# A change to a kernel

A Trainium2 kernel in Tile for eight cores. Each change is traced through the code before it is run; then its result is given, and at the end why.

## The inputs

From the reference program:

~~~python
D_MODEL = 1024
BATCH = 1
SEQ = 1024
DEPTH = 1
DEC_BATCH = 1
DEC_SEQ = 512
PAST_LEN = 128
MLA_HEADS = 4
MLA_NOPE = 128
MLA_ROPE = 64
MLA_VDIM = 128
MLA_Q_LORA = 256
MLA_KV_LORA = 128
MLA_WIDTH = MLA_HEADS * MLA_VDIM
MLA_SCALE = (MLA_NOPE + MLA_ROPE) ** -0.5
ROPE_BASE = 10000.0
Q_BLOCK = 128
POOL_WINDOWS = (2, 4, 8, 16)
POOL_GROUPS = len(POOL_WINDOWS)
POOL_WIDTH = D_MODEL // 4
POOL_GROUP_DIM = POOL_WIDTH // POOL_GROUPS
GLA_HEADS = 4
GLA_WIDTH = D_MODEL // 4
GLA_KEY = GLA_WIDTH // 2
GLA_DK = GLA_KEY // GLA_HEADS
GLA_DV = GLA_WIDTH // GLA_HEADS
GLA_GATE_RANK = 16
GLA_GATE_NORM = 16.0
GLA_CHUNK = 64
MIX_WIDTH = MLA_WIDTH + POOL_WIDTH + GLA_WIDTH
NORM_EPS = 1e-6
IN_SIZES = (MLA_Q_LORA, MLA_KV_LORA, MLA_ROPE, MLA_WIDTH,
            POOL_WIDTH, POOL_WIDTH,
            GLA_KEY, GLA_KEY, GLA_WIDTH, GLA_GATE_RANK, GLA_GATE_RANK, GLA_WIDTH)
IN_COLS = sum(IN_SIZES)
IN_SPLITS = tuple(int(v) for v in np.cumsum(IN_SIZES)[:-1])
def setup_float32(seed: int = 0) -> dict:
    key = jax.random.key(0)
    ks = jax.random.split(key, 20)
    f32 = jnp.float32
    def nrm(k, shape, fan_in):
        return jax.random.normal(k, shape, f32) * (fan_in ** -0.5)
    def gain(k, shape):
        return 1.0 + 0.02 * jax.random.normal(k, shape, f32)
    return {
        "x_prompt": jax.random.normal(ks[0], (BATCH, SEQ, D_MODEL), f32),
        "x_sample": jax.random.normal(ks[1], (DEC_BATCH, DEC_SEQ, D_MODEL), f32),
        "norm_g": gain(ks[2], (DEPTH, D_MODEL)),
        "w_in": nrm(ks[3], (DEPTH, D_MODEL, IN_COLS), D_MODEL),
        "q_norm_g": gain(ks[4], (DEPTH, MLA_Q_LORA)),
        "w_uq": nrm(ks[5], (DEPTH, MLA_Q_LORA, MLA_HEADS * (MLA_NOPE + MLA_ROPE)), MLA_Q_LORA),
        "kv_norm_g": gain(ks[6], (DEPTH, MLA_KV_LORA)),
        "w_ukv": nrm(ks[7], (DEPTH, MLA_KV_LORA, MLA_HEADS * (MLA_NOPE + MLA_VDIM)), MLA_KV_LORA),
        "w_pool": nrm(ks[8], (DEPTH, POOL_GROUPS, POOL_GROUP_DIM, POOL_GROUP_DIM), POOL_GROUP_DIM),
        "pool_scale": gain(ks[9], (DEPTH, POOL_WIDTH)),
        "gk_up_fwd": nrm(ks[10], (DEPTH, GLA_GATE_RANK, GLA_KEY), GLA_GATE_RANK),
        "gk_bias_fwd": 0.1 * jax.random.normal(ks[11], (DEPTH, GLA_KEY), f32),
        "gk_up_bwd": nrm(ks[12], (DEPTH, GLA_GATE_RANK, GLA_KEY), GLA_GATE_RANK),
        "gk_bias_bwd": 0.1 * jax.random.normal(ks[13], (DEPTH, GLA_KEY), f32),
        "gla_norm_g": gain(ks[14], (DEPTH, GLA_DV)),
        "w_out": nrm(ks[15], (DEPTH, MIX_WIDTH, D_MODEL), MIX_WIDTH),
        "final_norm_g": gain(ks[16], (D_MODEL,)),
    }
def setup_float32(seed=0):
    import zlib
    import numpy as np
    out = dict(_drawn_inputs(seed))
    spreads = {}
    factors = {'norm_g': 4.099,
     'q_norm_g': 34.569,
     'kv_norm_g': 31.957,
     'pool_scale': 85.51,
     'gk_up_fwd': 2.953,
     'gk_bias_fwd': 34.724,
     'gk_up_bwd': 2.968,
     'gk_bias_bwd': 35.704,
     'gla_norm_g': 200.0,
     'final_norm_g': 23.486}
    for name, (base, spread) in spreads.items():
        noise = np.random.default_rng([zlib.crc32(name.encode()), seed]).standard_normal(out[name].shape)
        drawn = base * np.exp(spread * noise) if base else spread * noise
        out[name] = __import__('jax').numpy.asarray(drawn.astype(out[name].dtype))
    for name, factor in factors.items():
        out[name] = (out[name] * factor).astype(out[name].dtype)
    return out
def setup_inputs():
    return {k: jnp.asarray(v).astype(jnp.bfloat16) for k, v in setup_float32(0).items()}
~~~

## The kernel

This version passes the check below. Parts that the changes do not touch are left out, as marked.

~~~python
import numpy as np
import ml_dtypes
from concourse import mybir
import concourse.bass as bass
import concourse.masks as masks
from concourse.libnrt import PhysicalAddress, get_dma_mask_from_physical, logical_to_physical_core_id
from concourse.kernels.custom_comms.operand import DstId, remote_transfer
A = mybir.AluOpType
F = mybir.ActivationFunctionType
X = mybir.AxisListType.X
EPS = 1e-6
WINDOWS = (2, 4, 8, 16)
LEVELS = (64, 32, 16, 8, 4, 2, 1)
NP, NS = 128, 64
NR = NP + NS
NA = NR + 32
MLA_SCALE = 192 ** -0.5
def input_shard_spec():
    return {}
def rope_np():
    inv = (1.0 / (10000.0 ** (np.arange(0, 64, 2, dtype=np.float32) / np.float32(64)))).astype(np.float32)
    c = np.zeros((8, 128, 2, NR), np.float32)
    for r in range(8):
        pos = np.concatenate([np.arange(NP) + NP * r, np.arange(NS) + NS * r]).astype(np.float32)
        ang = pos[None, :] * inv[:, None]
        co, si = np.cos(ang), np.sin(ang)
        c[r, :, 0] = np.concatenate([co, co, co, co], 0)
        c[r, :, 1] = np.concatenate([-si, si, -si, si], 0)
    return c
# ... lines 30 to 33 left out
        for base, n, S, cols in ((NP * r, NP, 1024, 0), (NS * r, NS, 512, NP)):
# ... lines 35 to 55 left out
def lvl_np():
    m = np.zeros((128, 6, 64), np.float32)
    j = np.arange(128)[:, None] % 32
    i = np.arange(64)[None, :] % 32
    for l, B in enumerate((16, 8, 4, 2, 1)):
        m[:, l] = ((j // (2 * B)) == (i // (2 * B))) & ((j // B) != (i // B))
    m[:, 5] = j == i
    return m.astype(ml_dtypes.bfloat16)
def comb_np():
    m = np.zeros((8, 128, 4, 9, 8), np.float32)
    for c in range(8):
        for s in range(8):
            for t in range(8):
                m[c, :, 0:2, s, t] = s < t < c
                m[c, :, 2:4, s, t] = c < t < s
            m[c, :, 0:2, 8, s] = s < c
            m[c, :, 2:4, 8, s] = s > c
    return m
def raw(ap, off, dims):
    return bass.AP(tensor=ap.tensor, offset=ap.offset + off, ap=[list(ap.ap[0])] + [list(d) for d in dims])
def kernel(tc, ins, outs):
    nc = tc.nc
    bf, f32 = mybir.dt.bfloat16, mybir.dt.float32
    V, S, G, PE, SY = nc.vector, nc.scalar, nc.gpsimd, nc.tensor, nc.sync
    W = ins["w_in"][0]
    groups = [list(range(8))]
    SYNC = mybir.DependencyInfo(mybir.DependencyClass.Sync, mybir.DependencyReason.DATA)
# ... lines 83 to 88 left out
    with tc.sbuf_pool(name="sb", bufs=1) as sb, tc.psum_pool(name="psa", bufs=4) as psa, tc.psum_pool(name="psb", bufs=1) as psb, tc.manual_schedule():
        cnt = [0]
        TAGS = {"wkr": ("wkr", 1), "cr": ("wkr", 1), "wA": ("wA", 1), "peX": ("wA", 1), "sq": ("sq", 2), "z": ("D", 2), "peP": ("pe", 2), "peS": ("pe", 2), "pTP": ("pT", 2), "pTS": ("pT", 2),
# ... lines 92 to 94 left out
        def T(shape, dt=bf, name=None):
            cnt[0] += 1
            if name in TAGS:
                tag, bufs = TAGS[name]
                return sb.tile(shape, dt, name=f"{name}{cnt[0]}", tag=tag, bufs=bufs)
            return sb.tile(shape, dt, name=f"{name or 't'}{cnt[0]}")
        def view(t, shape):
            n = int(np.prod(shape[1:]))
            ap = t[0:shape[0], 0:n]
            if len(shape) == 3:
                ap = ap.rearrange("p (a b) -> p a b", a=shape[1])
            elif len(shape) == 4:
                ap = ap.rearrange("p (a b c) -> p a b c", a=shape[1], b=shape[2])
            return ap
        def P1(shape, dt=f32):
            if dt == f32:
                return view(psa.tile([128, 512], f32, name="p1", tag="p1"), shape)
            return view(psa.tile([128, 1024], bf, name="p1b", tag="p1"), shape)
        big = [psb.tile([128, 2, 512], f32, name=f"big{i}") for i in range(2)]
        wA = T([128, 8, 448], name="wA")
        def load_wA(eng, q):
            eng.dma_start(out=wA[:, 4 * q:4 * q + 4, :], in_=W[512 * q:512 * q + 512, 0:448].rearrange("(k p) c -> p k c", p=128))
# ... lines 117 to 133 left out
        G.dma_start(out=prow2[0:2, :], in_=ins["pool_scale"][0].rearrange("(k p) -> k p", p=128))
        G.dma_start(out=prow2[2:3, 0:64], in_=ins["gla_norm_g"][:, :])
        G.dma_start(out=prow2[2:3, 64:128], in_=ins["gla_norm_g"][:, :])
        def wload(c0, c1, name):
            t = T([128, 8, c1 - c0], name=name)
            return t, SY.dma_start(out=t[:], in_=W[:, c0:c1].rearrange("(k p) c -> p k c", p=128))
        gat = [T([128, 7, 512], name="gat") for _ in range(3)]
# ... lines 141 to 164 left out
        def warm(n):
            spare = P1([128, 512])
            for _ in range(n):
                PE.matmul(spare, lhsT=zz[:, 0:128], rhs=zz[:], start=True, stop=True)
# ... lines 169 to 194 left out
        ys = [T([128, 512], name="ys") for _ in range(3)]
# ... lines 196 to 198 left out
        pair = T([128, 128], f32, name="pair")
        wo = T([128, 8, 1024], name="wo")
        wD = T([128, 8, 512], name="wD")
        wE = T([128, 8, 256], name="wE")
# ... lines 203 to 213 left out
        parh = T([128, 3], f32, name="parh")
        wukT = T([128, 4, 128], name="wukT")
        with tc.collective(replica_groups=groups, sems=6, shared_outs=[latP[:], latS[:], sta[:]] + [g[:] for g in gat]) as cc:
# ... lines 217 to 236 left out
            for q in range(4):
# ... lines 238 to 244 left out
                for kk in range(2):
                    k = q * 2 + kk
                    if q % 2:
                        S.activation(out=hT[:, k, 0:NR], in_=pt[:, kk, :], func=F.Copy, scale=par[:, k:k + 1])
                    else:
                        V.tensor_scalar(out=hT[:, k, 0:NR], in0=pt[:, kk, :], scalar1=par[:, k:k + 1], scalar2=None, op0=A.mult)
            pp2 = view(big[1][:, 1, 0:256].bitcast(bf), [128, 3])
            PE.transpose(pp2, prow2[:], idt[0:3, 0:3])
            V.tensor_scalar(out=parh[:], in0=pp2, scalar1=0.5, scalar2=None, op0=A.mult)
            def zT(out, w, c0, m):
                for k in range(8):
                    PE.matmul(out, lhsT=w[:, k, c0:c0 + m], rhs=hT[:, k, 0:NR], start=(k == 0), stop=(k == 7))
            def rows(dst, w, c0, lo, n):
                pv = P1([n, 256])
                for k in range(8):
                    PE.matmul(pv[:], lhsT=hT[:, k, lo:lo + n], rhs=w[:, k, c0:c0 + 256], start=(k == 0), stop=(k == 7))
                S.copy(out=dst[0:n], in_=pv[:])
            wkr = T([128, 8, 2, 128], name="wkr")
# ... lines 263 to 267 left out
            def rstd_from(ps, shape, name):
                l = T(shape, f32, name="ln")
                S.activation(out=l[:], in_=ps, func=F.Ln, bias=eps[:])
                r = T(shape, f32, name=name)
                S.activation(out=r[:], in_=l[:], func=F.Exp, scale=-0.5)
                return r
            pc = P1([128, NR])
            zT(pc[:], wA, 256, 128)
            csq = T([128, NR], name="csq")
            S.activation(out=csq[:], in_=pc[:], func=F.Square)
            pk = P1([128, 2, NR])
            for k in range(8):
                PE.matmul(pk[:, 0, :], lhsT=wkr[:, k, 0, :], rhs=hT[:, k, 0:NR], start=(k == 0), stop=(k == 7))
            pm = P1([128, 2, NR])
            PE.matmul(pm[:, 0, :], lhsT=ones_kv[:], rhs=csq[:], start=True, stop=True)
            for k in range(8):
# ... lines 284 to 286 left out
            sqh = T([32, 1024], name="sq")
            S.activation(out=sqh[:], in_=xh[:], func=F.Square, accum_out=ssh[:])
            S.activation(out=ssh[:], in_=ssh[:], func=F.Ln, scale=1.0 / 1024, bias=eps[0:32, :])
            rh = T([32, 1], f32, name="rh")
            S.activation(out=rh[:], in_=ssh[:], func=F.Exp, scale=-0.5)
            dih = T([32, 32], name="dih")
            tk = T([128, 2, NR], f32, name="tk")
            V.tensor_tensor(out=tk[:], in0=pk[:], in1=rope[:], op=A.mult)
            V.tensor_tensor(out=lat[:, 1, :], in0=tk[:, 0, :], in1=tk[:, 1, :], op=A.add)
            V.scalar_tensor_tensor(out=lat[:, 0, :], in0=pc[:], scalar=par[:, 10:11], in1=rkv[:], op0=A.mult, op1=A.mult)
            b1 = cc.remote_dma_broadcast_einops(latP[:], lat[:, :, 0:NP], remote_sem=cc.sems[0], repeat="R p a f -> S p a R f")
            cc.wait_inc(cc.sems[0], b1, acquire=[latP[:]])
            inc = cc.remote_dma_broadcast_einops(latS[:], lat[:, :, NP:NR], remote_sem=cc.sems[1], repeat="R p a f -> S p a R f")
            cc.wait_inc(cc.sems[1], inc, acquire=[latS[:]])
            V.tensor_copy(out=wC[0:1, 0, 0:1], in_=lat[0:1, 0, 0:1])
            SY.dma_start(out=wC[:], in_=W[:, 960:1472].rearrange("(k p) c -> p k c", p=128))
            SY.dma_start(out=ma[:], in_=ma_d[bass.ds(pid, 1)].rearrange("o p a t -> p (o a) t"))
            SY.dma_start(out=mb[:], in_=mb_d[bass.ds(pid, 1)].rearrange("o p a t -> p (o a) t"))
            for g in range(4):
                o = 64 * (g % 2)
                SY.dma_start(out=wp[o:o + 64, g // 2, o:o + 64], in_=ins["w_pool"][0, g])
            SY.dma_start(out=wD[:], in_=W[:, 448:960].rearrange("(k p) c -> p k c", p=128))
            SY.dma_start(out=wE[:], in_=W[:, 2016:2272].rearrange("(k p) c -> p k c", p=128))
            wqr = T([128, 2, 2, 256], name="wqr")
            for k in range(2):
# ... lines 312 to 316 left out
                G.tensor_copy(out=d1[:, :, 32:64], in_=src[:, :, 128:160])
            pq = P1([128, 2, NR])
            zT(pq[:, 0, :], wA, 0, 128)
            zT(pq[:, 1, :], wA, 128, 128)
            qsq = T([128, 2, NR], name="qsq")
            S.activation(out=qsq[:], in_=pq[:], func=F.Square)
            plr = big[0][0:32, 0, 0:NR]
            zT(plr, wB, 512, 32)
            lr = T([32, NR], name="lr")
            V.tensor_copy(out=lr[:], in_=plr)
# ... lines 327 to 334 left out
            for d in range(2):
                PE.matmul(pz[:, d, :], lhsT=up[:, 128 * d:128 * d + 128], rhs=lr[:], start=True, stop=True)
            pw = P1([128, 4, 128], bf)
            for h in range(4):
                PE.transpose(pw[:, h, :], wukv[:, h, 0:128], idt[:])
# ... lines 340 to 343 left out
            for d in range(2):
                S.activation(out=ab[:, d, :], in_=pz[:, d, :], func=F.Abs, bias=par[:, 11 + d:12 + d])
            zT(pqk[:, 1, :], wB, 128, 128)
            qlat = T([128, 4, NR], name="qlat")
            qn = T([128, 4, NR], name="qn")
            def q_nope(hp):
                pn = P1([128, 2, NR])
                for hh in range(2):
                    h = 2 * hp + hh
                    for k in range(2):
                        PE.matmul(pn[:, hh, :], lhsT=wuq[:, k, 192 * h:192 * h + 128], rhs=cq[:, k, :], start=(k == 0), stop=(k == 1))
                if hp:
                    V.tensor_copy(out=qn[:, 2:4, :], in_=pn[:])
                else:
                    S.copy(out=qn[:, 0:2, :], in_=pn[:])
            def q_rope(hp):
                pr = P1([128, 2, NR])
                for s in range(2):
                    for k in range(2):
                        PE.matmul(pr[:, s, :], lhsT=wqr[:, k, s, 128 * hp:128 * hp + 128], rhs=cq[:, k, :], start=(k == 0), stop=(k == 1))
                tq = T([128, 2, NR], f32, name="tq")
                V.tensor_tensor(out=tq[:], in0=pr[:], in1=rope[:], op=A.mult)
                for hh in range(2):
                    hs = slice(64 * hh, 64 * hh + 64)
                    G.tensor_tensor(out=qr[hs, 2 * hp + hh, :], in0=tq[hs, 0, :], in1=tq[hs, 1, :], op=A.add)
            def q_lat(hp):
                pl = P1([128, 2, NR])
                for hh in range(2):
                    PE.matmul(pl[:, hh, :], lhsT=wukT[:, 2 * hp + hh, :], rhs=qn[:, 2 * hp + hh, :], start=True, stop=True)
                S.copy(out=qlat[:, 2 * hp:2 * hp + 2, :], in_=pl[:])
            for d in range(2):
                V.tensor_scalar(out=nz[:, d, :], in0=pz[:, d, :], scalar1=par[:, 11 + d:12 + d], scalar2=-1.0, op0=A.add, op1=A.mult)
            q_nope(0)
            q_nope(1)
            q_rope(0)
            q_rope(1)
            S.activation(out=ab[:], in_=ab[:], func=F.Exp, scale=-1.0)
            S.activation(out=ab[:], in_=ab[:], func=F.Ln, bias=1.0)
            zT(pqk[:, 0, :], wB, 0, 128)
            q_lat(0)
            q_lat(1)
            V.scalar_tensor_tensor(out=Lg[:], in0=nz[:], scalar=0.0, in1=ab[:], op0=A.max, op1=A.add)
            V.tensor_tensor_scan(out=pln[:, 2, 1:NP], data0=onesr[:, 0:NP - 1], data1=Lg[:, 1, 0:NP - 1], initial=0.0, op0=A.mult, op1=A.add)
            V.tensor_tensor_scan(out=pln[:, 2, NP + 1:NR], data0=onesr[:, 0:NS - 1], data1=Lg[:, 1, NP:NR - 1], initial=0.0, op0=A.mult, op1=A.add)
            V.tensor_tensor_scan(out=pln[:, 0, 0:NP], data0=onesr[:, 0:NP], data1=Lg[:, 0, 0:NP], initial=0.0, op0=A.mult, op1=A.add)
            V.tensor_tensor_scan(out=pln[:, 0, NP:NR], data0=onesr[:, 0:NS], data1=Lg[:, 0, NP:NR], initial=0.0, op0=A.mult, op1=A.add)
            tot = T([128, 4], f32, name="tot")
            lastv = lambda ap: raw(ap, NP - 1, [[NS, 2]])
            ntot = T([128, 4], f32, name="ntot")
            V.tensor_copy(out=tot[:, 0:2], in_=lastv(pln[:, 0, :]))
            V.tensor_tensor(out=tot[:, 2:4], in0=lastv(pln[:, 2, :]), in1=lastv(Lg[:, 1, :]), op=A.add)
            V.tensor_scalar(out=ntot[:], in0=tot[:], scalar1=-1.0 / 16, scalar2=None, op0=A.mult)
            G.tensor_scalar(out=pln[:, 3, :], in0=pln[:, 0, :], scalar1=-1.0, scalar2=None, op0=A.mult)
            qk = T([128, 3, NR], name="qk")
            es = T([128, 4, NR], name="es")
            S.activation(out=qk[:, 1, :], in_=pqk[:, 1, :], func=F.Copy)
            S.activation(out=qk[:, 0, :], in_=pqk[:, 0, :], func=F.Copy, scale=32 ** -0.5)
            S.activation(out=qk[:, 2, :], in_=pqk[:, 0, :], func=F.Copy, scale=2 * 32 ** -0.5)
            S.preload_act_table_set("exp_and_others")
            ks = T([128, 2, NR], name="ks")
            uA = T([128, 256], name="uA")
            uB = T([96, 256], name="uB")
            kx = T([128, 2, 7, NR], name="kx")
            Ds = [T([128, 7, NR], f32, name="D") for _ in range(2)]
            def lev(y, ls):
                eng, D = (G, V)[1 - y], Ds[y]
                if 0 in ls and y:
                    eng.memset(D[:, 0, NP:NR], 0.0)
                base = pln[:, 2 * y, :]
                for l in ls:
                    B = LEVELS[l]
                    n = NP if B == 64 else NR
                    nb = n // (2 * B)
                    src = raw(base, 0, [[NR + B, 2], [2 * B, nb], [1, B]])
                    if y == 0:
                        mid = raw(base, B - 1, [[NR + 1, 2], [2 * B, nb], [0, B]])
                    else:
# ... lines 421 to 424 left out
            def levexp(y, a, b):
                S.activation(out=exs[y][:, a:b, :], in_=Ds[y][:, a:b, :], func=F.Exp, scale=1.0 / 16)
            def levmul(eng, y, a, b):
                eng.tensor_tensor(out=kx[:, y, a:b, :], in0=exs[y][:, a:b, :], in1=qk[:, 1 - y:2 - y, :].to_broadcast([128, b - a, NR]), op=A.mult)
            def state_rows():
                pkt = P1([128, 2, 2, 128], bf)
                for d in range(2):
                    PE.transpose(pkt[:, d, 0, :], ks[:, d, 0:NP], idt[:])
                    PE.transpose(pkt[0:64, d, 1, :], ks[:, d, NP:NR], idt[:])
                V.tensor_copy(out=ksrA[:], in_=pkt[:, :, 0, :])
                S.copy(out=ksrB[0:64], in_=pkt[0:64, :, 1, :])
            def state_send():
                pst = P1([128, 4, 64])
                for d in range(2):
                    for s in range(2):
# ... lines 440 to 442 left out
                V.tensor_copy(out=stt[:, 0:256].rearrange("p (a b) -> p a b", a=4), in_=pst[:])
                inc = cc.remote_dma_broadcast_einops(sta[:], stt[:], remote_sem=cc.sems[2], repeat="R p f -> S p R f")
                cc.wait_inc(cc.sems[2], inc, acquire=[sta[:]])
                V.tensor_copy(out=wo[0:1, 0, 0:1], in_=stt[0:1, 0:1])
                for k in range(0, 8, 2):
# ... lines 448 to 455 left out
            olT = T([128, 4, NR], name="olT")
            sg = T([128, 8, NR], name="sg")
            mix = T([128, 8, NR], name="mix")
            def keyrows(c, eng):
                pt = P1([128, 4, 128], bf)
                for j in range(4):
                    src = latSf[:, 128 * j:128 * j + 128] if c == 0 else latPf[:, 512 * (c - 1) + 128 * j:512 * (c - 1) + 128 * j + 128]
                    PE.transpose(pt[:, j, :], src, idt[:])
                if eng is S:
                    S.copy(out=cr[:, 4 * c:4 * c + 4, :], in_=pt[:])
                else:
                    V.tensor_copy(out=cr[:, 4 * c:4 * c + 4, :], in_=pt[:])
            peX = []
            def pe_tile(c0, n):
                if not peX:
                    peX.append(T([128, 3072], name="peX"))
                return peX[0][:, c0:c0 + n]
            class Soft:
                def __init__(self, ps, n, pe):
                    self.ps, self.n, self.pe = ps, n, pe
                    self.mx, self.nb, self.sm, self.rs = (T([128, 1], f32, name=x) for x in ("mx", "nb", "sm", "rs"))
                def max(self):
                    V.tensor_reduce(out=self.mx[:], in_=self.ps, axis=X, op=A.max)
                    V.tensor_scalar(out=self.nb[:], in0=self.mx[:], scalar1=-MLA_SCALE, scalar2=None, op0=A.mult)
                def exp(self):
                    S.activation(out=self.pe[:], in_=self.ps, func=F.Exp, scale=MLA_SCALE, bias=self.nb[:], accum_out=self.sm[:])
                def norm(self, eng):
                    V.reciprocal(out=self.rs[:], in_=self.sm[:])
                    eng.tensor_scalar(out=self.pe[:], in0=self.pe[:], scalar1=self.rs[:], scalar2=0.5, op0=A.mult, op1=A.mult)
            def head_scores(h):
                ps = big[h % 2]
                for n in range(2):
                    o = ps[:, n, :]
                    PE.matmul(o, lhsT=qlat[:, h, 0:NP], rhs=latPf[:, 512 * n:512 * n + 512], start=True, stop=False)
                    PE.matmul(o, lhsT=qr[:, h, 0:NP], rhs=krP[:, 512 * n:512 * n + 512], start=False, stop=True)
                return Soft(ps[:].rearrange("p a b -> p (a b)"), 1024, pe_tile(1024 * h - 2048, 1024) if h > 1 else T([128, 1024], name="peP")[:])
            def head_tr(sx, eng=None):
                pt = P1([128, 8, 128], bf)
                for j in range(8):
                    PE.transpose(pt[:, j, :], sx.pe[:, 128 * j:128 * j + 128], idt[:])
                pT = T([128, 8, 128], name="pTP")
                if eng is S:
                    S.copy(out=pT[:], in_=pt[:])
                else:
                    V.tensor_copy(out=pT[:], in_=pt[:])
                return pT
            def head_pv(h, pT):
                pol = P1([128, 128])
                for j in range(8):
                    PE.matmul(pol[:], lhsT=cr[:, 4 + j, :], rhs=pT[:, j, :], start=(j == 0), stop=(j == 7))
                S.copy(out=olT[:, h, 0:NP], in_=pol[:])
            def samp_scores(pair):
                ps = P1([128, 512])
                for st in range(2):
                    for hh in range(2):
                        h = 2 * pair + hh
                        PE.matmul(ps[64 * hh:64 * hh + 64, :], lhsT=(qr if st else qlat)[:, h, NP:NR], rhs=krS if st else latSf, start=(st == 0), stop=(st == 1),
                                  tile_position=(0, 64 * hh), skip_group_check=True)
                return Soft(ps[:], 512, pe_tile(2048 + 512 * pair, 512))
            def samp_tr(sx):
                pt = P1([128, 4, 128], bf)
                for j in range(4):
                    PE.transpose(pt[:, j, :], sx.pe[:, 128 * j:128 * j + 128], idt[:])
                pT = T([128, 4, 128], name="pTS")
                S.copy(out=pT[:], in_=pt[:])
                return pT
            def samp_pv(pair, pT):
                pol = P1([128, 128])
                for j in range(4):
                    PE.matmul(pol[:], lhsT=cr[:, j, :], rhs=pT[:, j, :], start=(j == 0), stop=(j == 3))
                S.copy(out=olT[:, 2 * pair:2 * pair + 2, NP:NR], in_=pol[:].rearrange("p (h t) -> p h t", h=2))
            def values(hp, lo, n):
                pov = P1([128, 2, n])
                for hh in range(2):
                    h = 2 * hp + hh
                    PE.matmul(pov[:, hh, :], lhsT=wukv[:, h, 128:256], rhs=olT[:, h, lo:lo + n], start=True, stop=True)
                V.tensor_tensor(out=mix[:, 2 * hp:2 * hp + 2, lo:lo + n], in0=pov[:], in1=sg[:, 2 * hp:2 * hp + 2, lo:lo + n], op=A.mult)
            def gate_mm(w, c0):
                pg = P1([128, 2, NR])
                zT(pg[:, 0, :], w, c0, 128)
                zT(pg[:, 1, :], w, c0 + 128, 128)
                return pg
            def gate_tanh(pg):
                th = T([128, 2, NR], name="th")
                S.activation(out=th[:], in_=pg[:], func=F.Tanh, scale=0.5)
                return th
            def gate_mul(i, pg, th):
                V.scalar_tensor_tensor(out=sg[:, 2 * i:2 * i + 2, :], in0=th[:], scalar=1.0, in1=pg[:], op0=A.add, op1=A.mult)
            hd = [head_scores(0)]
            rows(vA, wB, 256, 0, 128)
            rows(vB, wB, 256, 128, 64)
            hd[0].max()
            V.tensor_scalar(out=dih[:], in0=idt[0:32, 0:32], scalar1=rh[:], scalar2=None, op0=A.mult)
            V.tensor_scalar(out=pln[:, 1, :], in0=pln[:, 2, :], scalar1=-1.0, scalar2=None, op0=A.mult)
            V.memset(Ds[0][:, 0, NP:NR], 0.0)
            keyrows(1, S)
            hd.append(head_scores(1))
            lev(0, (0, 1, 2))
            hd[0].exp()
            S.activation(out=es[:, 1, :], in_=pln[:, 2, :], func=F.Exp, scale=-1.0 / 16)
            for i, (a, b) in enumerate(((0, NP), (NP, NR))):
                S.activation(out=es[:, 0, a:b], in_=pln[:, 0, a:b], func=F.Exp, scale=1.0 / 16, bias=ntot[:, i:i + 1])
            ph = P1([128, 8, 32])
            for k in range(8):
                PE.matmul(ph[:, k, :], lhsT=xh[:, k * 128:(k + 1) * 128], rhs=dih[:], start=True, stop=True)
            lev(1, range(0, 7))
            rows(uA, wC, 0, 0, 128)
            lev(0, (3, 4, 5, 6))
            hd.append(head_scores(2))
            hd[1].max()
            V.tensor_tensor(out=ks[:], in0=es[:, 0:2, :], in1=qk[:, 1:2, :].to_broadcast([128, 2, NR]), op=A.mult)
            V.tensor_tensor(out=hT[:, :, NR:NA], in0=ph[:], in1=par[:, 0:8].unsqueeze(2).to_broadcast([128, 8, 32]), op=A.mult)
            V.tensor_copy(out=stt[:, 256:260], in_=tot[:])
            V.tensor_tensor(out=stt[:, 260:264], in0=tot[:], in1=stt[:, 256:260], op=A.subtract)
            levexp(0, 0, 7)
            hd[1].exp()
            keyrows(2, S)
            state_rows()
            hd[2].max()
            rows(uB, wC, 0, 128, 96)
            state_send()
            levmul(G, 0, 4, 7)
            levmul(V, 0, 0, 4)
            hd[0].norm(G)
            hd.append(head_scores(3))
            levexp(1, 0, 7)
            hd[2].exp()
            hd[3].max()
            levmul(G, 1, 4, 7)
            levmul(V, 1, 0, 4)
            g2 = gate_mm(wC, 256)
            hd[3].exp()
            th2 = gate_tanh(g2)
            hd[1].norm(G)
            aP = T([128, 4, NP], name="aP")
            qs = T([128, 2, NR], name="qs")
            tT = T([128, 4, 8], f32, name="tTf")
            V.tensor_tensor(out=tT[:].rearrange("p s r -> p r s"), in0=sta[:, :, 256:260], in1=sta[:, :, 260:264], op=A.add)
            te = T([128, 4, 8, 8], f32, name="te")
            V.tensor_tensor(out=te[:], in0=comb[:, :, 0:8, :], in1=tT[:].unsqueeze(2).to_broadcast([128, 4, 8, 8]), op=A.mult)
            we = T([128, 4, 8], f32, name="we")
            V.tensor_reduce(out=we[:], in_=te[:], axis=X, op=A.add)
            gate_mul(2, g2, th2)
            S.activation(out=we[:], in_=we[:], func=F.Exp, scale=-1.0 / 16)
            wv = T([128, 8, 4], f32, name="wv")
            V.tensor_tensor(out=wv[:].rearrange("p r s -> p s r"), in0=we[:], in1=comb[:, :, 8, :], op=A.mult)
            pr8 = T([128, 8, 256], name="pr8")
            def weigh(eng, r0, r1):
                eng.tensor_tensor(out=pr8[:, r0:r1, :].rearrange("p r (a b) -> p r a b", a=4), in0=sta[:, r0:r1, 0:256].rearrange("p r (a b) -> p r a b", a=4),
                                  in1=wv[:, r0:r1, :].unsqueeze(3).to_broadcast([128, r1 - r0, 4, 64]), op=A.mult)
            weigh(G, 4, 8)
            weigh(V, 0, 4)
            def mini(h, c, m, blk, kap, qap):
                PE.matmul(big[h // 2][32 * blk:32 * blk + m, h % 2, c:c + m], lhsT=kap, rhs=qap, start=True, stop=True, tile_position=(32 * h, 32 * blk))
            RS = [slice(32 * h, 32 * h + 32) for h in range(4)]
            dg = [T([128, 2, 64], name="dg") for _ in range(2)]
            for hp in range(2):
                hset = (2 * hp, 2 * hp + 1)
                hs = slice(2 * hp, 2 * hp + 2)
                for b in range(2):
                    for h in hset:
# ... lines 617 to 622 left out
                for l in range(2, 8):
                    for blk in range(4):
                        for s in range(2):
# ... lines 626 to 629 left out
                            for h in hset:
                                if l < 7:
                                    mini(h, c, 32, blk, kx[RS[h], 0, l, t0:t0 + 32], kx[RS[h], 1, l, t0:t0 + 32])
                                else:
                                    mini(h, c, 32, blk, qk[RS[h], 1, t0:t0 + 32], qk[RS[h], 2, t0:t0 + 32])
            def diag(hp, l):
                V.copy_predicated(out=dg[hp][:], mask=lvl[:, l:l + 1, :].to_broadcast([128, 2, 64]).bitcast(mybir.dt.uint16),
                                  data=big[hp][:, :, 64 * l:64 * l + 64])
            def offdiag(hp):
                hs = slice(2 * hp, 2 * hp + 2)
                for b in range(2):
                    S.copy(out=aP[64 * b:64 * b + 64, hs, 64 - 64 * b:128 - 64 * b], in_=big[hp][64 * b:64 * b + 64, :, 384:448])
                for blk in range(4):
                    p = blk ^ 1
                    S.copy(out=aP[32 * blk:32 * blk + 32, hs, 32 * p:32 * p + 32], in_=big[hp][32 * blk:32 * blk + 32, :, 448:480])
                for blk in range(2):
                    p = blk ^ 1
                    S.copy(out=aS[32 * blk:32 * blk + 32, hs, 32 * p:32 * p + 32], in_=big[hp][32 * blk:32 * blk + 32, :, 480:512])
            def place(hp, eng):
                hs = slice(2 * hp, 2 * hp + 2)
                for blk in range(4):
                    eng.tensor_copy(out=aP[32 * blk:32 * blk + 32, hs, 32 * blk:32 * blk + 32], in_=dg[hp][32 * blk:32 * blk + 32, :, 0:32])
                for blk in range(2):
                    eng.tensor_copy(out=aS[32 * blk:32 * blk + 32, hs, 32 * blk:32 * blk + 32], in_=dg[hp][32 * blk:32 * blk + 32, :, 32:64])
            offdiag(0)
            offdiag(1)
            pT0 = head_tr(hd[0], S)
            g0 = gate_mm(wD, 0)
            th0 = gate_tanh(g0)
            S.activation(out=es[:, 2, :], in_=pln[:, 3, :], func=F.Exp, scale=1.0 / 16)
            for i, (a, b) in enumerate(((0, NP), (NP, NR))):
                S.activation(out=es[:, 3, a:b], in_=pln[:, 2, a:b], func=F.Exp, scale=1.0 / 16, bias=ntot[:, 2 + i:3 + i])
            for l in range(6):
                for hp in range(2):
                    diag(hp, l)
            pT1 = head_tr(hd[1], S)
            g3 = gate_mm(wE, 0)
            th3 = gate_tanh(g3)
            S.preload_act_table_set("natural_log_exp_and_others")
            place(0, G)
            place(1, V)
            gate_mul(0, g0, th0)
            V.tensor_tensor(out=qs[:], in0=es[:, 2:4, :], in1=qk[:, 0:1, :].to_broadcast([128, 2, NR]), op=A.mult)
            pin = P1([128, 4, 64])
            for r in range(8):
                PE.matmul(pin[:], lhsT=idt[:], rhs=pr8[:, r, :], start=(r == 0), stop=(r == 7))
            sin = T([128, 4, 64], name="sin")
            V.tensor_copy(out=sin[:], in_=pin[:])
            gate_mul(3, g3, th3)
            po = [view(big[i][:, 0, :], [128, NR]) for i in range(2)]
            REG = [(i, hh, s) for s in range(2) for i in range(2) for hh in range(2)]
            col = ((0, NP), (NP, NR))
            for i, hh, s in REG:
                a, b = col[s]
                h = 2 * i + hh
                PE.matmul(po[i][64 * hh:64 * hh + 64, a:b], lhsT=(vB if s else vA)[:, 64 * h:64 * h + 64], rhs=(aS if s else aP)[:, h, :],
                          start=(s == 0), stop=False, tile_position=(0, 64 * hh), skip_group_check=True)
            for d in range(2):
                for i, hh, s in REG:
                    a, b = col[s]
                    h = 2 * i + hh
                    hs = slice(32 * h, 32 * h + 32)
                    PE.matmul(po[i][64 * hh:64 * hh + 64, a:b], lhsT=sin[hs, 2 * d + s, :], rhs=qs[hs, d, a:b], start=False, stop=(d == 1 and s == 1),
                              tile_position=(32 * h, 64 * hh), skip_group_check=True)
            head_pv(0, pT0)
            osq = T([128, 2, NR], name="osq")
            for i in range(2):
                S.activation(out=osq[:, i, :], in_=po[i][:], func=F.Square)
            hd[2].norm(V)
            head_pv(1, pT1)
            pms = P1([128, 2, NR])
            for i in range(2):
                PE.matmul(pms[:, i, :], lhsT=ones_b[:], rhs=osq[:, i, :], start=True, stop=True)
            pT2 = head_tr(hd[2], V)
            ro = rstd_from(pms[:], [128, 2, NR], "ro")
            hd[3].norm(V)
            g1 = gate_mm(wD, 256)
            ppl = P1([128, 2, NR])
            for gp in range(2):
                for st in range(2):
                    for gg_ in range(2):
                        g = 2 * gp + gg_
                        o = ppl[64 * gg_:64 * gg_ + 64, gp, :]
                        if st == 0:
                            PE.matmul(o, lhsT=uB[:, 64 * g:64 * g + 64], rhs=mb[:, g, :], start=True, stop=False, tile_position=(0, 64 * gg_), skip_group_check=True)
                        else:
                            PE.matmul(o[:, 0:NP], lhsT=uA[:, 64 * g:64 * g + 64], rhs=ma[:, g, :], start=False, stop=True, tile_position=(0, 64 * gg_), skip_group_check=True)
            pld = T([128, 2, NR], name="pld")
            S.copy(out=pld[:], in_=ppl[:])
            pT3 = head_tr(hd[3], V)
            gg = T([128, 2, NR], f32, name="gg")
            V.tensor_tensor(out=gg[:], in0=ro[:], in1=sg[:, 6:8, :], op=A.mult)
            for i in range(2):
                V.scalar_tensor_tensor(out=mix[:, 6 + i, :], in0=po[i][:], scalar=parh[:, 2:3], in1=gg[:, i, :], op0=A.mult, op1=A.mult)
            th1 = gate_tanh(g1)
            S.preload_act_table_set("natural_log_exp_and_others")
            gate_mul(1, g1, th1)
            head_pv(2, pT2)
            py = P1([128, 2, NR])
            for i in range(2):
                PE.matmul(py[:, i, :], lhsT=wp[:, i, :], rhs=pld[:, i, :], start=True, stop=True)
            for i in range(2):
                V.scalar_tensor_tensor(out=mix[:, 4 + i, :], in0=py[:, i, :], scalar=parh[:, i:i + 1], in1=sg[:, 4 + i, :], op0=A.mult, op1=A.mult)
            head_pv(3, pT3)
            values(0, 0, NP)
            values(1, 0, NP)
            sS = [samp_scores(0)]
            sS[0].max()
            sS.append(samp_scores(1))
            sS[0].exp()
            sS[1].max()
            keyrows(0, S)
            sS[1].exp()
            sS[0].norm(V)
            sS[1].norm(V)
            def project(i):
                lo, x, y = 64 * i, (xa, xa, xbf)[i], ys[i]
                o = big[i][:, 1, :] if i < 2 else P1([128, 512])
                sel = idt[:, 64:128] if i == 1 else idt[:, 0:64]
                for c in range(2):
                    PE.matmul(o[64 * c:64 * c + 64, :], lhsT=sel, rhs=x[:, 512 * c:512 * c + 512], start=True, stop=False, tile_position=(0, 64 * c), skip_group_check=True)
                for k in (4, 5, 6, 7, 0, 1, 2, 3):
                    for c in range(2):
                        PE.matmul(o[64 * c:64 * c + 64, :], lhsT=mix[:, k, lo:lo + 64], rhs=wo[:, k, 512 * c:512 * c + 512], start=False, stop=(k == 3), tile_position=(0, 64 * c), skip_group_check=True)
                ss = T([128, 1], f32, name="sso")
                sq = T([128, 512], name="sq")
                S.activation(out=sq[:], in_=o, func=F.Square, accum_out=ss[:])
                z = T([128, 512], f32, name="z")
                V.tensor_tensor(out=z[:], in0=o, in1=fgS[:], op=A.mult)
                def fin():
                    ps = P1([128, 1])
                    PE.matmul(ps, lhsT=pair[:], rhs=ss[:], start=True, stop=True)
                    l = T([128, 1], f32, name="lo")
                    S.activation(out=l[:], in_=ps, func=F.Ln, scale=1.0 / 1024, bias=eps[:])
                    r = T([128, 1], f32, name="ro")
                    S.activation(out=r[:], in_=l[:], func=F.Exp, scale=-0.5)
                    V.tensor_scalar(out=y[:], in0=z[:], scalar1=r[:], scalar2=None, op0=A.mult)
                return fin
            def gather(parts):
                for arm in tc.SwitchCoreId([mybir.EngineType.Pool], n=256):
                    me = arm.logical % 8
                    d0 = logical_to_physical_core_id(arm.logical - me, arm.node_id_4, trn_type="TRN2")
                    m = get_dma_mask_from_physical(arm.pa.phys, d0)
                    eng = [e for e in range(16) if m >> e & 1][:8]
                    to = PhysicalAddress.from_phys(d0)
                    for src, dst, sem in parts:
                        if me:
                            cc.remote_dma_fused([remote_transfer(dst_ids=[DstId(rid=to.rid, pnc=to.pnc)], dma_engine_mask=sum(1 << e for e in eng),
                                                                 remote_sem=sem.sem, src=src, dst=dst[:, me - 1, :])])
                        else:
                            cc.wait_inc(sem, 56, acquire=[dst])
            def own(i):
                for c in range(2):
                    cs = slice(512 * c, 512 * c + 512)
                    SY.dma_start(out=outs[0][0, 64 * i:64 * i + 64, cs] if i < 2 else outs[1][0, 0:64, cs], in_=ys[i][64 * c:64 * c + 64, :])
            def others(i):
                for c in range(2):
                    cs = slice(512 * c, 512 * c + 512)
                    if i < 2:
                        o = outs[0][0, 128:1024, cs].rearrange("(r q p) c -> q p r c", q=2, p=64)[i]
                    else:
                        o = outs[1][0, 64:512, cs].rearrange("(r p) c -> p r c", p=64)
                    SY.dma_start(out=o, in_=gat[i][64 * c:64 * c + 64, :, :])
            fA = project(0)
            q0 = samp_tr(sS[0])
            fA()
            fB = project(1)
            gather([(ys[0][:], gat[0][:], cc.sems[3])])
            q1 = samp_tr(sS[1])
            samp_pv(0, q0)
            fB()
            gather([(ys[1][:], gat[1][:], cc.sems[4])])
            samp_pv(1, q1)
            values(0, NP, NS)
            values(1, NP, NS)
            fS = project(2)
            fS()
            gather([(ys[2][:], gat[2][:], cc.sems[5])])
            own(0)
            own(1)
            with tc.If(pid == 0):
                others(0)
            own(2)
            with tc.If(pid == 0):
                others(1)
                others(2)
~~~

## The check

Each version is built for the chip and then run in the instruction-level simulator with its race detector on. The run must end, and the outputs must be finite and agree with the reference within bounds. A version can fail by a data race, a semaphore race, a deadlock, NaN or inf, wrong values, a read of memory that it has not written, or a refusal by the build. The simulator fills memory that was never written with NaN and refuses most reads of bytes that still belong to an earlier tile. Tile gives a tile its slot at its first write; tiles of one tag take their slots in the order in which the code first writes them, while other ready work may be reordered; a deadlock over slots is found when the kernel is built. The race detector takes semaphore waits and drains, with what follows from them, as order. Queue order serves between TensorE's matmuls and transposes, except in the row-tile case below; on another engine it does not order a compute instruction's write after an earlier compute instruction's read, whatever the distance. It also counts as data races, when nothing orders them, two engines on one PSUM bank and 32-partition quadrant, reads included; two matmuls from different row tiles of one tiling mode into one bank and quadrant; and two Pool instructions in which different Q7 cores both read or both write the same 16 partitions, the cores being counted from each operand's start partition. A wait on an engine's compute instruction covers its earlier compute instructions. Most reads of SBUF or PSUM bytes last written under another tensor's name are refused, padding included.

## Change 1, to the kernel above

~~~diff
--- before.py
+++ after.py
@@ -399,7 +399,6 @@
             S.activation(out=qk[:, 1, :], in_=pqk[:, 1, :], func=F.Copy)
             S.activation(out=qk[:, 0, :], in_=pqk[:, 0, :], func=F.Copy, scale=32 ** -0.5)
             S.activation(out=qk[:, 2, :], in_=pqk[:, 0, :], func=F.Copy, scale=2 * 32 ** -0.5)
-            S.preload_act_table_set("exp_and_others")
             ks = T([128, 2, NR], name="ks")
             uA = T([128, 256], name="uA")
             uB = T([96, 256], name="uB")
@@ -530,17 +529,20 @@
                     h = 2 * hp + hh
                     PE.matmul(pov[:, hh, :], lhsT=wukv[:, h, 128:256], rhs=olT[:, h, lo:lo + n], start=True, stop=True)
                 V.tensor_tensor(out=mix[:, 2 * hp:2 * hp + 2, lo:lo + n], in0=pov[:], in1=sg[:, 2 * hp:2 * hp + 2, lo:lo + n], op=A.mult)
+            def gate_half(pg, i, w, c0):
+                zT(pg[:, i, :], w, c0 + 128 * i, 128)
             def gate_mm(w, c0):
                 pg = P1([128, 2, NR])
-                zT(pg[:, 0, :], w, c0, 128)
-                zT(pg[:, 1, :], w, c0 + 128, 128)
+                gate_half(pg, 0, w, c0)
+                gate_half(pg, 1, w, c0)
                 return pg
             def gate_tanh(pg):
-                th = T([128, 2, NR], name="th")
-                S.activation(out=th[:], in_=pg[:], func=F.Tanh, scale=0.5)
+                th = T([128, 2, NR], f32, name="th")
+                S.activation(out=th[:], in_=pg[:], func=F.Exp, scale=-1.0)
+                G.tensor_scalar(out=th[:], in0=th[:], scalar1=1.0, scalar2=-1.0, op0=A.add, op1=A.pow)
                 return th
             def gate_mul(i, pg, th):
-                V.scalar_tensor_tensor(out=sg[:, 2 * i:2 * i + 2, :], in0=th[:], scalar=1.0, in1=pg[:], op0=A.add, op1=A.mult)
+                V.scalar_tensor_tensor(out=sg[:, 2 * i:2 * i + 2, :], in0=th[:], scalar=2.0, in1=pg[:], op0=A.mult, op1=A.mult)
             hd = [head_scores(0)]
             rows(vA, wB, 256, 0, 128)
             rows(vB, wB, 256, 128, 64)
@@ -587,6 +589,8 @@
             hd[3].exp()
             th2 = gate_tanh(g2)
             hd[1].norm(G)
+            g0 = P1([128, 2, NR])
+            gate_half(g0, 0, wD, 0)
             aP = T([128, 4, NP], name="aP")
             qs = T([128, 2, NR], name="qs")
             tT = T([128, 4, 8], f32, name="tTf")
@@ -653,22 +657,23 @@
                     eng.tensor_copy(out=aS[32 * blk:32 * blk + 32, hs, 32 * blk:32 * blk + 32], in_=dg[hp][32 * blk:32 * blk + 32, :, 32:64])
             offdiag(0)
             offdiag(1)
+            gate_half(g0, 1, wD, 0)
+            th0 = gate_tanh(g0)
             pT0 = head_tr(hd[0], S)
-            g0 = gate_mm(wD, 0)
-            th0 = gate_tanh(g0)
+            for l in range(6):
+                for hp in range(2):
+                    diag(hp, l)
+                if l == 2:
+                    gate_mul(0, g0, th0)
+            hd[2].norm(G)
+            g3 = gate_mm(wE, 0)
             S.activation(out=es[:, 2, :], in_=pln[:, 3, :], func=F.Exp, scale=1.0 / 16)
             for i, (a, b) in enumerate(((0, NP), (NP, NR))):
                 S.activation(out=es[:, 3, a:b], in_=pln[:, 2, a:b], func=F.Exp, scale=1.0 / 16, bias=ntot[:, 2 + i:3 + i])
-            for l in range(6):
-                for hp in range(2):
-                    diag(hp, l)
+            th3 = gate_tanh(g3)
             pT1 = head_tr(hd[1], S)
-            g3 = gate_mm(wE, 0)
-            th3 = gate_tanh(g3)
-            S.preload_act_table_set("natural_log_exp_and_others")
             place(0, G)
             place(1, V)
-            gate_mul(0, g0, th0)
             V.tensor_tensor(out=qs[:], in0=es[:, 2:4, :], in1=qk[:, 0:1, :].to_broadcast([128, 2, NR]), op=A.mult)
             pin = P1([128, 4, 64])
             for r in range(8):
@@ -676,6 +681,8 @@
             sin = T([128, 4, 64], name="sin")
             V.tensor_copy(out=sin[:], in_=pin[:])
             gate_mul(3, g3, th3)
+            hd[3].norm(G)
+            head_pv(0, pT0)
             po = [view(big[i][:, 0, :], [128, NR]) for i in range(2)]
             REG = [(i, hh, s) for s in range(2) for i in range(2) for hh in range(2)]
             col = ((0, NP), (NP, NR))
@@ -691,19 +698,26 @@
                     hs = slice(32 * h, 32 * h + 32)
                     PE.matmul(po[i][64 * hh:64 * hh + 64, a:b], lhsT=sin[hs, 2 * d + s, :], rhs=qs[hs, d, a:b], start=False, stop=(d == 1 and s == 1),
                               tile_position=(32 * h, 64 * hh), skip_group_check=True)
-            head_pv(0, pT0)
             osq = T([128, 2, NR], name="osq")
             for i in range(2):
                 S.activation(out=osq[:, i, :], in_=po[i][:], func=F.Square)
-            hd[2].norm(V)
             head_pv(1, pT1)
             pms = P1([128, 2, NR])
             for i in range(2):
                 PE.matmul(pms[:, i, :], lhsT=ones_b[:], rhs=osq[:, i, :], start=True, stop=True)
-            pT2 = head_tr(hd[2], V)
             ro = rstd_from(pms[:], [128, 2, NR], "ro")
-            hd[3].norm(V)
+            gg = T([128, 2, NR], f32, name="gg")
+            V.tensor_tensor(out=gg[:], in0=ro[:], in1=sg[:, 6:8, :], op=A.mult)
+            for i in range(2):
+                V.scalar_tensor_tensor(out=mix[:, 6 + i, :], in0=po[i][:], scalar=parh[:, 2:3], in1=gg[:, i, :], op0=A.mult, op1=A.mult)
+            pT2 = head_tr(hd[2], S)
             g1 = gate_mm(wD, 256)
+            sS = [samp_scores(0)]
+            sS[0].max()
+            th1 = gate_tanh(g1)
+            head_pv(2, pT2)
+            pT3 = head_tr(hd[3], S)
+            gate_mul(1, g1, th1)
             ppl = P1([128, 2, NR])
             for gp in range(2):
                 for st in range(2):
@@ -716,29 +730,17 @@
                             PE.matmul(o[:, 0:NP], lhsT=uA[:, 64 * g:64 * g + 64], rhs=ma[:, g, :], start=False, stop=True, tile_position=(0, 64 * gg_), skip_group_check=True)
             pld = T([128, 2, NR], name="pld")
             S.copy(out=pld[:], in_=ppl[:])
-            pT3 = head_tr(hd[3], V)
-            gg = T([128, 2, NR], f32, name="gg")
-            V.tensor_tensor(out=gg[:], in0=ro[:], in1=sg[:, 6:8, :], op=A.mult)
-            for i in range(2):
-                V.scalar_tensor_tensor(out=mix[:, 6 + i, :], in0=po[i][:], scalar=parh[:, 2:3], in1=gg[:, i, :], op0=A.mult, op1=A.mult)
-            th1 = gate_tanh(g1)
-            S.preload_act_table_set("natural_log_exp_and_others")
-            gate_mul(1, g1, th1)
-            head_pv(2, pT2)
+            sS[0].exp()
+            sS.append(samp_scores(1))
+            sS[1].max()
+            head_pv(3, pT3)
             py = P1([128, 2, NR])
             for i in range(2):
                 PE.matmul(py[:, i, :], lhsT=wp[:, i, :], rhs=pld[:, i, :], start=True, stop=True)
             for i in range(2):
                 V.scalar_tensor_tensor(out=mix[:, 4 + i, :], in0=py[:, i, :], scalar=parh[:, i:i + 1], in1=sg[:, 4 + i, :], op0=A.mult, op1=A.mult)
-            head_pv(3, pT3)
             values(0, 0, NP)
             values(1, 0, NP)
-            sS = [samp_scores(0)]
-            sS[0].max()
-            sS.append(samp_scores(1))
-            sS[0].exp()
-            sS[1].max()
-            keyrows(0, S)
             sS[1].exp()
             sS[0].norm(V)
             sS[1].norm(V)
@@ -791,15 +793,16 @@
                         o = outs[1][0, 64:512, cs].rearrange("(r p) c -> p r c", p=64)
                     SY.dma_start(out=o, in_=gat[i][64 * c:64 * c + 64, :, :])
             fA = project(0)
+            keyrows(0, S)
             q0 = samp_tr(sS[0])
+            q1 = samp_tr(sS[1])
             fA()
+            gather([(ys[0][:], gat[0][:], cc.sems[3])])
             fB = project(1)
-            gather([(ys[0][:], gat[0][:], cc.sems[3])])
-            q1 = samp_tr(sS[1])
             samp_pv(0, q0)
+            samp_pv(1, q1)
             fB()
             gather([(ys[1][:], gat[1][:], cc.sems[4])])
-            samp_pv(1, q1)
             values(0, NP, NS)
             values(1, NP, NS)
             fS = project(2)
~~~

### Trace

1. The diff, hunk by hunk.
- 399: the `exp_and_others` preload goes.
- 530: `gate_half` is split from `gate_mm`. `gate_tanh` makes an f32 `th`, takes Exp, and a Pool add/pow follows. `gate_mul` uses scalar 2.0 with mult.
- 587: `g0`, a `p1` tile, gets its first half early.
- 653: second half of `g0` and `th0` after `offdiag`. `gate_mul(0, ...)` moves inside the diag loop, `hd[2].norm` goes to Pool, `g3` moves up, a preload goes.
- 676: `hd[3].norm(G)` and `head_pv(0, pT0)` come before `po`.
- 691: `gg` and mix rows 6-7 come earlier; `pT2` is copied by ScalarE; `g1`, `sS[0]`, `pT3` are reordered.
- 716: the second preload goes; `sS` steps are spread out; `keyrows(0, S)` leaves.
- 791: `keyrows(0, S)` and both `samp_tr` calls follow `project(0)`; the first gather precedes `project(1)`.

2. Gate arithmetic. Before: (tanh(g/2)+1)·g = 2·sigmoid(g)·g. After: e = exp(-g), then (e+1)^-1 = sigmoid(g), then `scalar=2.0 ... op0=A.mult, op1=A.mult` gives 2·sigmoid(g)·g. At g = 0: 1·g before, 0.5·2·g after, equal.
Can exp overflow? `norm_g` is about 4.1 and `w_in` has variance 1/1024, so g has a spread near 4; even -30 gives 1e13, well inside fp32. The pow base is at least 1, so there is no zero or negative base. No NaN and no changed value.

3. Operands of the new Pool instruction. `G.tensor_scalar(out=th[:], in0=th[:], ...)` reads and writes SBUF, so the ban on GpSimd touching PSUM (the Trainium skill's PSUM page) is met; `pg` is read only by S and V. It is one elementwise in-place pass starting at partition 0, so each core rewrites its own partitions. `gate_mul` has one PSUM input, `pg`, and one SBUF input, `th`. Whether Pool takes `A.pow` the Trainium skill does not say; this stays a small open build risk.

4. Size of `th`. It goes from 2·192·2 = 768 B to 2·192·4 = 1536 B per partition. With four separate slots the growth is 3072 B, with shared slots less. The TAGS lines that would say are partly left out and the total cannot be formed.
If `th` shares one slot, does a cycle arise? Order: th2, th0, th3, th1. `gate_mul(2)` precedes th0's Exp, `gate_mul(0)` precedes th3's, and `gate_mul(3)` precedes th1's. Even one slot turns over.

5. PSUM slots: `p1` has four banks, and the `big` tiles have the other four. Around `g0`: `g2` and `g0` are live, `gate_mul(2)` frees `g2`, and the minis write `big`. Then `pt` of `pT0`, `g3`, `pt` of `pT1`. At `g3` the holders can be g0, pt0, g3; at `pT1` the fourth slot is the one `g2` left. `gate_mul(0)` stands in V's stream before anything that needs pt1. V there waits for Pool's th0, Pool for S's Exp, S for `gate_half(g0, 1)`, which PE issues ahead of `head_tr(hd[0], S)`. No cycle.
Later: g1, ps0, pol2, pt3 fill four. `ppl` needs one back; S copies pol2 and pt3 out with no need of `ppl`, and `gate_mul(1)` frees g1. ps1 lives through `head_pv(3)`, py and two `values`; pol3 is copied by S before `sS[1].exp()`, so the second `pov` has a slot.
Tail: keyrows pt, q0 pt, q1 pt, then `fA`'s ps, each copied out by S at once.

6. Accumulation bits in `g0`. The second half begins with `start=(k == 0)` in the same bank, much later. By the skill's PSUM page the first matmul clears the bank's bits, not its data. Half 0 (columns 0-191) was already complete and is never accumulated again; half 1 uses columns 192-383. S and V read only after half 1, so no second engine meets PE on that bank unless Tile's dependencies permit it, and they cover both halves.

7. Tag `pT`, two slots, shared by `pTP` and `pTS`. First writes: pT0, pT1, pT2, pT3, q0, q1. pT2 needs pT0's last reader `head_pv(0)`, now earlier. pT3 needs pT1's reader, `head_pv(1)`, which precedes it. q0 needs `head_pv(2)`, q1 needs `head_pv(3)`; both are issued before `project(0)`. Then `samp_pv(0, q0)` reads q0. Is q1 before `samp_pv(0)` a trap? No: its slot is pT3's, not q0's.

8. Moved reads. `samp_scores` reads `qlat`, `qr`, `latSf` and `krS`. The first two are written in the q_lat and q_rope calls, long before. `latS` is acquired by `cc.wait_inc(cc.sems[1], inc, acquire=[latS[:]])` before all heads. The definition of `krS` is left out; it is not guessed at.
`sS[0].pe` covers columns 2048-2559 of `peX`, `sS[1].pe` 2560-3071; hd[2] and hd[3] use 0-2047, so the early exponent does not touch Pool's norm data.
`keyrows(0, S)` writes `cr[:, 0:4]`; `head_pv` reads `cr[:, 4 + j]`, and only `samp_pv` reads 0-3, after the moved call. Closed.

9. `gg` needs `sg[:, 6:8]`, written by `gate_mul(3, ...)` before `po`; `ro` and `po` are finished above it. `values(1, ...)` needs `sg[:, 2:4]` from `gate_mul(1)`, still earlier. Mix rows 4-5 use `sg[:, 4:6]` from gate 2. All of `mix[:, :, 0:128]` is written before `project(0)`.

10. The norms on Pool. Each has `V.reciprocal` of `sm`, then Pool scales `pe`. `hd[2]` is transposed after `ro`, `hd[3]` after `head_pv(2)`; both readers follow under Tile's dependencies.
Does Pool wait in a circle? Its stream is th0, norm 2, th3, place(0), norm 3, th1. place(0) waits for diag level 5; V reaches it after `gate_mul(0)`, which needs only th0. norm 3's reciprocal follows `gate_mul(3)`, needing th3, already past. No circle.

11. Pool neighbours: `place(0, G)` has operands starting at 32, 64, 96, so cores 0-1 serve them, while `hd[3].norm(G)` starts at 0 and core 6 serves 96-111. The tiles differ (`dg`/`aP` against `peX`), so no bytes are stale. Under the check's Q7 rule the partitions overlap, and no printed wait orders this pair through V. `weigh(G, 4, 8)` then `place(0, G)` is of the same kind in the version above, with no printed order either, and met no objection. Tile owns the semaphores here, which makes a separate failure unlikely, though the printed lines do not prove it.

12. Activation tables. Exp and Ln remain, with Copy, Square and Abs as cheap functions. The skill's ScalarE page says the back end places a load before any activation that needs one, so removing preloads costs time at most. Tanh is no longer called by the gates.

13. Tail gathers. Semaphores 3, 4, 5 still serve `gat[0]`, `gat[1]`, `gat[2]` once each, waiting for 56. The first gather follows `fA()`, which writes `ys[0]`; `project(1)` adds no Pool work. No increment moves to another semaphore.

14. Weighing. Slots, tags, values, moved reads and semaphores close. What is left: Pool's pow at build, step 11's core overlap, and some SBUF growth. The riskiest new access is Pool's in-place sigmoid between S and V, closed by Tile's dependencies on `th`, which `gate_mul` reads afterwards. The forecast is a pass.

Verdict before the run: it passes the check (chance of passing: 79 in 100).

### Result

The version was refused by the build.

~~~text
AssertionError: tensor_scalar on nc.gpsimd: op0=add and op1=pow must each be one of bypass, add, subtract, mult, max, min, is_equal, is_gt, is_ge, is_le, is_lt, the Pool engine's TENSOR_SCALAR op set (neuron-cc: NCC_IXCG966 "Instruction engine check failed (Pool)"; a bit-vector op pair is a Vector-engine-only form there, NCC_IBIR766). not_equal and the bit-vector ops run on nc.vector.tensor_scalar; divide, pow, mod and abs_max on neither engine's tensor_scalar
~~~

## Why change 1 failed

Another version passed the same check. Against the failing version (the hunks that bear on the fault; 5 others are left out):

~~~diff
--- before.py
+++ after.py
@@ -537,12 +538,11 @@
                 gate_half(pg, 1, w, c0)
                 return pg
             def gate_tanh(pg):
-                th = T([128, 2, NR], f32, name="th")
-                S.activation(out=th[:], in_=pg[:], func=F.Exp, scale=-1.0)
-                G.tensor_scalar(out=th[:], in0=th[:], scalar1=1.0, scalar2=-1.0, op0=A.add, op1=A.pow)
+                th = T([128, 2, NR], name="th")
+                S.activation(out=th[:], in_=pg[:], func=F.Tanh, scale=0.5)
                 return th
             def gate_mul(i, pg, th):
-                V.scalar_tensor_tensor(out=sg[:, 2 * i:2 * i + 2, :], in0=th[:], scalar=2.0, in1=pg[:], op0=A.mult, op1=A.mult)
+                V.scalar_tensor_tensor(out=sg[:, 2 * i:2 * i + 2, :], in0=th[:], scalar=1.0, in1=pg[:], op0=A.add, op1=A.mult)
             hd = [head_scores(0)]
             rows(vA, wB, 256, 0, 128)
             rows(vB, wB, 256, 128, 64)
~~~

The change rewrote `gate_tanh`, replacing the Tanh activation by an Exp on ScalarE followed by `G.tensor_scalar(out=th[:], in0=th[:], scalar1=1.0, scalar2=-1.0, op0=A.add, op1=A.pow)`. `G` is `nc.gpsimd`. The message gives the deciding rule: each op of a Pool `tensor_scalar` must be one of bypass, add, subtract, mult, max, min and five comparisons. `add` is in that set and `pow` is not, so the build asserts. The first instruction to meet it is likely the one from `th2 = gate_tanh(g2)`, the first call in the code's order; the message does not name the call. Moving the line to `nc.vector` would not help, since the message says that `pow` runs on neither engine's `tensor_scalar`.

The hunk of the repair that is printed removes the instruction. It restores `func=F.Tanh, scale=0.5` and the bf16 `th`, and `gate_mul` returns to `scalar=1.0` with `op0=A.add`. That is a cure: no `pow` remains in the gate, and (tanh(g/2)+1)·g equals 2·sigmoid(g)·g, so the value is kept. The 5 other hunks are not printed; the text above the diff leaves them out as not bearing on the fault.

On a chip. The build refuses this version, so no program exists and nothing reaches a chip.

The trace in hindsight. Step 3 was the place. It wrote "Whether Pool takes `A.pow` the Trainium skill does not say; this stays a small open build risk", and step 14 still forecast a pass. Memory space and partition ownership were tested; the op's legality was left open and then weighed as small. The printed code gave a warning: the Pool `tensor_scalar` calls visible in the passing kernel use only `A.mult`, and the reciprocal is taken by `V.reciprocal`, so `A.pow` on `G` was a new op with nothing in that code to support it. The exact op set stands in the message.

Step 2 checked the arithmetic of an instruction that could not be built. Its values hold: a spread near 4 follows from the printed `norm_g` factor and the scale of `w_in`, and fp32 has ample room for the exponent of 30.

Step 11 named a possible Pool overlap between `place(0, G)` and `hd[3].norm(G)`. The refusal came before any run, and the printed hunk does not show whether the passing version keeps that order of calls, so nothing here settles the point.

To carry over. When a change puts a new ALU op on a GpSimd `tensor_scalar`, check both ops against the Pool set in the message before tracing order or values. An op that nothing printed supports there, such as `pow`, should weigh heavily against a pass.
